# A change to a kernel

A Trainium2 kernel in raw Bass. Each change is traced through the code before it is run; then its result is given, and at the end why.

## The inputs

From the reference program:

~~~python
D_MODEL = 1024
BATCH = 1
SEQ = 512
DEPTH = 1
GRID_W = 64
N_HEADS = 8
HEAD_DIM = 64
ATTN_WIDTH = N_HEADS * HEAD_DIM
CONV_WIDTH = D_MODEL // 2
CONV_K = 3
WIN_ROWS_MAX = 8
WIN_COLS = 16
Q_COL_BLOCK = 16
KEY_COL_SPAN = 32
D_FF = 4 * D_MODEL
EPS = 1e-6
NEG_INF = -1e30
PROJ_SPLITS = [ATTN_WIDTH, ATTN_WIDTH, ATTN_WIDTH, CONV_WIDTH, CONV_WIDTH, CONV_WIDTH, D_MODEL]
PROJ_WIDTH = 3 * ATTN_WIDTH + 3 * CONV_WIDTH + 2 * D_MODEL
DEPTH_2 = 2
N_A_LAYERS = DEPTH_2 // 2
N_B_LAYERS = DEPTH_2 - N_A_LAYERS
D_FF_2 = 2816
RMS_EPS = 1e-6
RWKV_HEAD = 64
RWKV_HEADS = D_MODEL // RWKV_HEAD
DECAY_LORA = 64
AAA_LORA = 64
GATE_LORA = 128
GN_EPS = 64e-5
ATT_HEAD = 64
Q_HEADS = D_MODEL // ATT_HEAD
KV_HEADS = 4
GROUP = Q_HEADS // KV_HEADS
WINDOW = 128
BLOCK = 128
KV_WIDTH = KV_HEADS * ATT_HEAD
MASK_VALUE = -1e30
_drawn_inputs = setup_inputs
def setup_inputs(seed=0):
    out = dict(first_inputs(seed))
    for name, value in second_inputs(seed + 1).items():
        if name != "x":
            out[name + "_2"] = value
    return out
def setup_inputs(seed=0):
    import zlib
    import numpy as np
    out = dict(_drawn_inputs(seed))
    spreads = {}
    factors = {'q_norm_g': 8.0,
     'k_norm_g': 8.0,
     'rwkv_w1_2': 8.0,
     'rwkv_w2_2': 8.0,
     'rwkv_gn_b_2': 3.492,
     'attn_b_q_2': 8.0}
    for name, (base, spread) in spreads.items():
        noise = np.random.default_rng([zlib.crc32(name.encode()), seed]).standard_normal(out[name].shape)
        drawn = base * np.exp(spread * noise) if base else spread * noise
        out[name] = __import__('jax').numpy.asarray(drawn.astype(out[name].dtype))
    for name, factor in factors.items():
        out[name] = (out[name] * factor).astype(out[name].dtype)
    return out
~~~

## The kernel

This version passes the check below. Parts that the changes do not touch are left out, as marked.

~~~python
from contextlib import ExitStack
import numpy as np
from concourse import mybir
from concourse.alu_op_type import AluOpType as ALU
F32 = mybir.dt.float32
F32R = mybir.dt.float32r
ACT = mybir.ActivationFunctionType
AX_X = mybir.AxisListType.X
P = 128
T = 512
D = 1024
NT = D // P
# ... lines 13 to 37 left out
VEC = {}
# ... lines 39 to 43 left out
    VEC[_name] = _v
    _v += _k
NVEC = _v
# ... lines 47 to 77 left out
def scan_restart():
    return np.broadcast_to((np.arange(T) % CH != 0).astype(np.float32), (P, T)).copy()
NA_CLASS = (0, 1, 1, 2)
NA_KEY0 = (0, 8, 24, 32)
def na_tables():
# ... lines 83 to 87 left out
    for n, j in enumerate((0, 1, 3)):
# ... lines 89 to 101 left out
def build(nc, x_in, stream, vec_in, cst_in, spread_in, restart_in, bias_in, mask_in, swa_in,
          x_out):
    ctx = ExitStack()
    with ctx:
# ... lines 106 to 109 left out
        vecs = sb("vecs", [P, NVEC])
# ... lines 111 to 113 left out
        omu = sb("omu", [P, 48])
# ... lines 115 to 125 left out
        scratch = sb("scratch", [P, 4, T])
# ... lines 127 to 134 left out
        ps = ctx.enter_context(nc.psum_tensor("ps", [P, 8, 512], F32))
        spill = nc.dram_tensor("spill", [8, P, NT, T], F32).ap()
        R_, K_, V_, LW_, A_, G_, Y_, BON_ = range(8)
        S = {n: sem(n) for n in (
# ... lines 139 to 145 stand in the diff
            "t_made", "mix_made", "mix_hi", "mix_lo", "lora_mm", "lora_tanh", "lora_hi", "lora_lo", "lora_out", "lora_g_out", "spilled", "a_spilled",
            "v_spilled", "lw_loaded", "a_loaded", "r_loaded", "k_loaded", "v_loaded", "kk_sq", "kk_sum", "kk_max", "kk_root", "kk_recip",
            "cum_made", "kkc_made", "at_made", "grown_made", "inv_made", "rkw_made", "rk_made", "prep_done",
# ... lines 149 to 156 left out
        def vec(name, k=0):
            return vecs[:, VEC[name] + k:VEC[name] + k + 1]
        def pairs(t):
            return t[:, :, 0:T].rearrange("p (a b) t -> p a b t", b=2)
        def banks(a, n=2):
            return ps[:, a:a + n, :]
# ... lines 163 to 166 left out
        rows16b = scratch[0:16, 2, :]
# ... lines 168 to 176 left out
        LORA_AT = {out: n for n, out in enumerate(LORA_OUTS)}
# ... lines 178 to 184 left out
        def u_now(k):
            return ybuf[:, k, 1:T + 1]
# ... lines 187 to 194 left out
        vb_buf = scratch[:, 2, :].rearrange("p (b k) -> p b k", b=2)
        vt_buf = scratch[:, 3, :].rearrange("p (b a k) -> p b a k", b=2, a=2)
        NORMS = ["first", "mlp"]
        for f in range(4):
            NORMS += [f"ffn{f}_post"] if f == 2 else [f"ffn{f}_pre", f"ffn{f}_post"]
            if f == 0:
                NORMS += ["mixer0_pre", "mixer0_post"]
            if f == 1:
                NORMS += ["kv"]
            if f == 2:
                NORMS += ["mixer1_pre", "mixer1_post"]
        NORM = {n: i for i, n in enumerate(NORMS)}
        PRE = [n for n in NORMS if not n.endswith("post")]
        SPLIT_NO = {n: i for i, n in enumerate(n for n in PRE if n != "mixer0_pre")}
        POST_NO = {n: i for i, n in enumerate([n for n in NORMS if n.endswith("post")])}
        PRE_AFTER = {"mixer0_post": "ffn1_pre", "ffn1_post": "kv", "ffn2_post": "mixer1_pre", "mixer1_post": "ffn3_pre"}
        SPLIT_BY_POST = set(PRE_AFTER.values())
# ... lines 212 to 224 stand in the diff
                "ffn0_pre": "norm_g0", "ffn0_post": "norm_g1", "mixer0_pre": "norm_g2", "mixer0_post": "norm_g3",
                "ffn1_pre": "norm_g4", "ffn1_post": "norm_g5", "ffn2_pre": "norm_g6", "ffn2_post": "norm_g7",
                "mixer1_pre": "norm_g8", "mixer1_post": "norm_g9", "ffn3_pre": "norm_g10", "ffn3_post": "norm_g11"}
        PAIR_STEPS = {}
        made = 0
        for cn in range(4):
            PAIR_STEPS[f"mlp{cn}"] = made
            made += 4
        for f in range(4):
            for cn, n in enumerate(FFN_CHUNKS):
                PAIR_STEPS[f"ffn{f}_{cn}"] = made
                made += n // 2
# ... lines 237 to 242 left out
        IN_LW, IN_K, IN_R = scratch[:, 0, :], scratch[:, 1, :], scratch[:, 2, :]
# ... lines 244 to 252 left out
        def in_a(m):
            return scratch[:, 3, :] if m % 2 == 0 else work[:, 21, :]
# ... lines 255 to 370 left out
        def _(sp):
            sp.dma_start(vecs[:], vec_in).then_inc(S["vecs_loaded"], 16)
# ... lines 373 to 409 left out
        def _(pool):
# ... lines 411 to 423 left out
            def lo_by_halves(n, count):
# ... lines 425 to 429 left out
                pool.drain()
                pool.sem_inc(S["lo_made"], 1)
            def rwkv_pool():
                pool.wait_ge(S["v_spilled"], 64)
                for m in range(1, NT):
# ... lines 435 to 438 left out
                    pool.drain()
# ... lines 440 to 447 left out
                    tt(rw("dg", m).rearrange("p (n t) -> p n t", t=CH), c("eye").unsqueeze(1).broadcast_to([P, NCH, 64]),
                       grown[:, :, 64:65].broadcast_to([P, NCH, 64]), ALU.mult)
# ... lines 450 to 453 left out
                    pool.drain()
# ... lines 455 to 460 left out
            def gated(m):
# ... lines 462 to 464 left out
                tt(work[:, m, :], work[:, m, :], work[:, 8 + m, :], ALU.add)
                pool.drain()
# ... lines 467 to 486 left out
            for name, n in POST_NO.items():
                end = FIRST[AFTER_POST[name]] + 1 if name in AFTER_POST else SLABS - 1
# ... lines 489 to 497 left out
                done = end
                if name not in AFTER_POST:
                    lo(end, 1)
# ... lines 501 to 509 stand in the diff
            def slab_start(first, i, s):
                pe.wait_ge(S["lo_made"], i * 2 + (first + s + 1))
                if first or not isinstance(i, int):
# ... lines 513 to 547 left out
            def eager_out(key, first, kt):
                def pair_made(k):
# ... lines 550 to 552 left out
                    elif k % 2 == 0:
                        pe.wait_ge(banks_free[1], (first - kt) // 2 + k // 2 + 1)
                eager_slab(first, hid_hi, hid_lo, kt, pair_made)
            def pre_slabs(name, first, count, hi=act_hi, lo=act_lo):
                eager_slab(first, hi, lo, NT, lambda k: pe.wait_ge(S["ulo_made"], NT * SPLIT_NO[name] + k + 1))
                if name == "first":
                    pe.wait_ge(S["consts_loaded"], 16)
                slab(first, 0, 1, hi, lo, early=lambda: sums(name), middle=lambda: spread_rms(name))
                if count > 2:
                    slabs(first, count, hi, lo, begin=1)
            def post_slabs(name, first, hi, lo, kt=8, eager=None, begin=0):
                for i in range(begin, 2):
                    for s in range(2):
                        if eager is not None and i + s == 0:
# ... lines 567 to 573 stand in the diff
                sum_of(name, 7, False, True).then_inc(S["sum_mm"], 1)
                spread_rms(name)
                stay_warm(4, bank=1 if name in AFTER_POST else 3)
            def stay_warm(n, bank):
                for _ in range(n):
                    mm(ps[:, bank, :], c("ones"), cst[:, 0:512], start=True, stop=True)
            def wide_slab(first, s, hi, lo, k0):
                slab_start(first, 0, s)
                for m in range(4):
                    for k in range(4):
                        a = k * 512 + m * 128
                        wh, wl = w_hi[:, s, a:a + 128], w_lo[:, s, a:a + 128]
                        out = ps[:, 4 * s + m, :]
                        mm(out, wh, hi[:, k0 + k, :], start=(k == 0), stop=False)
                        mm(out, wh, lo[:, k0 + k, :], start=False, stop=False)
# ... lines 589 to 595 stand in the diff
                for t in range(4):
                    inst = mm(ps[:, 4, t:t + 1], squares(name)[:, k, 128 * t:128 * t + 128], c("mean", n=1),
                              start=(start and t == 0), stop=stop, skip_group_check=True)
                return inst
            def spread_rms(name):
                pe.wait_ge(S["rstd_made"], NORM[name] + 1)
                spread_column().then_inc(S["rstd_mm"], 1)
            def spread_column():
                for t in range(4):
                    inst = mm(ps[:, 5, 128 * t:128 * t + 128], small[:, 8 + t:9 + t].broadcast_to([P, 128]), c("ident"), start=True, stop=True)
                return inst
            def ffn(f):
                for cn, kt in enumerate(FFN_CHUNKS):
# ... lines 609 to 611 left out
                    else:
                        if cn == 0:
                            eager_slab(first, act_hi, act_lo, NT, lambda k: pe.wait_ge(S["ulo2_made"], k + 1))
# ... lines 615 to 621 left out
            def attention(a, q_of, k_of, v_of):
                g0, steps = 16 * a, STEPS[a]
                for t in range(steps + 4):
                    if a == 1 and t == 3:
                        pe.wait_ge(banks_free[1], FIRST["o2"] // 2)
                    if t < steps:
                        if t >= 2:
                            pe.wait_ge(S["at_added"], g0 + t - 1)
                        elif a == 1:
                            pe.wait_ge(S["at_sink"], t + 1)
                        for h in range(2):
                            out = ps[:, SCORE_BANKS[t % 2] + h, :]
                            for part, keys in enumerate(k_of(t, h)):
# ... lines 635 to 637 left out
                        if t < 4:
                            stay_warm(1, bank=5 if a else 4)
# ... lines 640 to 744 left out
            def out_products(s, k, begin=False, end=False):
                pe.wait_ge(S["gn_lo"], SPLITS.index(k) + 1)
# ... lines 747 to 749 left out
            def output_step(kind, k):
                pe.wait_ge(S["gn_lo"], SPLITS.index(k) + 1)
# ... lines 752 to 757 left out
            def rwkv_pe(begin, end):
                seen = {}
                def made(name, count):
# ... lines 761 to 823 left out
            def qk_sums():
                for n, pair in enumerate((0, 2, 1, 3)):
# ... lines 826 to 862 left out
            for cn in range(4):
                if cn == 0:
                    pre_slabs("mlp", FIRST["mlp_in0"], 4)
                else:
# ... lines 867 to 875 stand in the diff
            slab(FIRST["r"], 0, 1, act_hi, act_lo)
            slabs(FIRST["r"], 4, act_hi, act_lo, begin=1)
            n = FIRST["lora"]
            pe.wait_ge(S["lo_made"], n + 1)
            pe.wait_ge(banks_free[0], n // 2)
            for kind, col in enumerate((0, 0, 128)):
# ... lines 882 to 898 left out
            for at, (kind, m) in enumerate(LORA_OUTS):
# ... lines 900 to 921 left out
            stay_warm(6, bank=7)
# ... lines 923 to 953 left out
        def _(act):
            af = nc.scalar.activation
            def hi_next(first, i, s):
# ... lines 957 to 959 left out
                nc.scalar.copy(w_hi[:, 1 - s, :], w_raw[:, 1 - s, :]).then_inc(S["hi_made"], 1)
# ... lines 961 to 986 left out
            def square_of_x(name, n):
                af(square_pair(name, n), pairs(x)[:, n], ACT.Square).then_inc(S["sq_made"], 1)
            def root(name):
                halved = name.startswith("ffn") and name.endswith("post")
                act.wait_ge(S["sum_mm"], NORM[name] + 1)
# ... lines 992 to 997 stand in the diff
            def pre(name, free, x_ready):
                act.wait_ge(S["slab_mm"], free)
                for k in range(NT):
                    x_ready(k)
                    dst = hid_hi if name == "kv" else act_hi
                    af(dst[:, k, :], x[:, k, :], ACT.Copy, scale=vec(GAIN[name], k)).then_inc(S["uhi_made"], 1)
                    if k % 2:
                        square_of_x(name, k // 2)
            def second_hi():
                for k in range(NT):
# ... lines 1008 to 1017 stand in the diff
            def hid_half(key, i, s, pair=None):
                act.wait_ge(S["prod_made"], i + (PAIR_STEPS[key] + 1) if pair is None else i * 2 + (PAIR_STEPS[key] + s + 1))
                nc.scalar.copy(pairs(hid_hi)[:, i if pair is None else pair], banks(2 * s)).then_inc(S["hid_hi_made"], 1)
            def post_slabs(name, first, head=None, second=True):
                for n in range(3):
# ... lines 1023 to 1027 left out
                    af(square_pair(name, n), pairs(ybuf)[:, n], ACT.Square).then_inc(S["sq_made"], 1)
# ... lines 1029 to 1032 left out
                af(squares(name)[:, 6, :], ybuf[:, 6, 0:T], ACT.Square).then_inc(S["half_sq"], 1)
                n = first + 5
                if name in WEIGHTS_EARLY:
                    act.wait_ge(raw_loaded[1], (n // 2 + 1) * 16)
                    act.wait_ge(S["slab_mm"], n - 1)
                    nc.scalar.copy(w_hi[:, 1, 0:1024], w_raw[:, 1, 0:1024]).then_inc(S["hi_half"], 1)
                act.wait_ge(banks_free[1], first // 2 + 2)
                af(squares(name)[:, 7, :], ybuf[:, 7, 0:T], ACT.Square).then_inc(S["sq_made"], 1)
                if name in WEIGHTS_EARLY:
                    nc.scalar.copy(w_hi[:, 1, 1024:2048], w_raw[:, 1, 1024:2048]).then_inc(S["hi_made"], 1)
                root(name)
            def ffn(f, free=None, x_ready=None):
                if f != 2:
                    pre(f"ffn{f}_pre", free, x_ready)
                for cn, n in enumerate(FFN_CHUNKS):
                    first = FIRST[f"ffn{f}_in{cn}"]
                    key = f"ffn{f}_{cn}"
                    def silu(i):
                        act.wait_ge(S["gate_scaled"], i + (GATE_STEPS[key] + 1))
                        af(banks(0), banks(0), ACT.Silu).then_inc(S["gate_made"], 1)
# ... lines 1053 to 1069 left out
            def attention(a):
                g0, steps = 16 * a, STEPS[a]
                for t in range(steps + 3):
                    if a == 0 and 3 <= t <= steps + 2:
# ... lines 1074 to 1077 left out
                        nc.scalar.copy(vt_buf[:, u % 2, :, :], ps[:, 5, 0:256].rearrange("p (a k) -> p a k", a=2)).then_inc(S["at_vtok"], 1)
                    if 3 <= t <= steps + 2:
# ... lines 1080 to 1083 left out
                        nc.scalar.copy(pt_buf[:, u % 2, :, :, :],
# ... lines 1085 to 1089 left out
                        for h in range(2):
                            p = p_buf[:, t % 4, h, 0:KEYS[a]]
                            inst = af(p, p, ACT.Exp, bias=tiny(NEG_MAX, t)[:, h:h + 1], accum_out=tiny(SUM, t)[:, h:h + 1])
                        inst.then_inc(S["at_exp"], 1)
# ... lines 1094 to 1101 stand in the diff
                if k:
                    act.wait_ge(S["mix_made"], NT * j + k)
                    nc.scalar.copy(MIX_TO[j][0][:, k - 1, :], mix_bank(NT * j + k - 1)).then_inc(S["mix_hi"], 1)
            def rwkv_act():
                norm_of_x("mixer0_pre", x_after("ffn0_post"))
                r0, n0, k0 = FIRST["r"], FIRST["lora"], FIRST["k"]
# ... lines 1108 to 1113 stand in the diff
                hi_next(r0, 0, 1)
                keep(r0, work, 0)
                for k in range(NT + 1):
# ... lines 1117 to 1134 left out
                nc.scalar.copy(lora_hidden(0), ps[0:64, 0, :]).then_inc(S["lora_hi"], 1)
                nc.scalar.copy(lora_hidden(1), ps[64:128, 1, :]).then_inc(S["lora_hi"], 1)
# ... lines 1137 to 1139 left out
                nc.scalar.copy(lora_hidden(2), ps[:, 2, :]).then_inc(S["lora_hi"], 1)
                act.wait_ge(S["spilled"], 16)
                for k in range(NT + 1):
                    for kind in range(2) if k < NT else ():
                        act.wait_ge(S["lora_mm"], 3 + LORA_AT[kind, k])
                        af(work[:, 8 * kind + k, :], lora_bank(kind, k), ACT.Sigmoid, bias=vec(("w0", "a0")[kind], k)).then_inc(S["lora_out"], 1)
# ... lines 1146 to 1170 left out
                for n in range(4):
                    i, s = divmod(n, 2)
                    hi_next(FIRST["v"], i, s)
                    if n == 0:
                        for m in range(NT):
                            af(work[:, m, :], work[:, 8 + m, :], ACT.Square, scale=vec("k_k", m)).then_inc(S["kk_sq"], 1)
# ... lines 1177 to 1191 left out
                    nc.scalar.copy(pairs(v_tiles)[:, n], banks(2 * s)).then_inc(banks_free[s], 1)
                    act.wait_ge(banks_free[s], FIRST["v"] // 2 + i + 1)
                    act.dma_start(pairs(spill[V_])[:, n], pairs(v_tiles)[:, n]).then_inc(S["v_spilled"], 16)
# ... lines 1195 to 1197 left out
            def keys(m):
# ... lines 1199 to 1201 left out
                af(kkc, IN_K, ACT.Copy, scale=vec("k_k", m)).then_inc(S["kkc_made"], 1)
                act.wait_ge(S["a_loaded"], 16 * (m + 1))
                af(rw("K", m), in_a(m), ACT.Identity, scale=vec("k_a", m), bias=oma[:, m:m + 1]).then_inc(S["at_made"], 1)
# ... lines 1205 to 1209 left out
            def rwkv_act_jobs():
                for kind, m in ORDER:
                    if kind == "LY0":
                        act.wait_ge(S["job_mm"], JOB[kind, m])
                        af(rk_sums, c("blk1"), ACT.Copy, scale=vec("r_k", m)).then_inc(S["rkw_made"], 1)
# ... lines 1215 to 1230 left out
                    if kind == ("gq" if m < NT - 1 else "scale"):
                        act.wait_ge(S["dve_jobs"], OUT["bonus", m][1])
                        af(work[:, 8 + m, :], work[:, 8 + m, :], ACT.Identity, bias=vec("gn_b", m)).then_inc(S["gn_affine"], 1)
                    if kind == "split":
                        act.wait_ge(S["gn_gated"], m + 1)
                        act.wait_ge(S["dve_jobs"], OUT["Q", NT - 2][1])
                        nc.scalar.copy(hid_hi[:, m, :], work[:, m, :]).then_inc(S["gn_hi"], 1)
# ... lines 1238 to 1255 left out
            act.wait_ge(S["spare_set"], 1)
            act.wait_ge(S["vecs_loaded"], 16)
            act.wait_ge(raw_loaded[0], 16)
            nc.scalar.copy(w_hi[:, 0, :], w_raw[:, 0, :]).then_inc(S["hi_made"], 1)
            for k in range(NT):
                if k % 4 == 0:
                    act.wait_ge(S["x2_loaded"] if k else S["x_loaded"], 16)
                af(act_hi[:, k, :], x[:, k, :], ACT.Copy, scale=vec(GAIN["first"], k)).then_inc(S["uhi_made"], 1)
# ... lines 1264 to 1269 left out
            def square_qk(i, s):
                for n in (s, 2 + s):
                    act.wait_ge(banks_free[s], 4 + n // 2)
                    af(pairs(area)[:, 8 + n // 2 * 4 + s], pairs(work)[:, n], ACT.Square).then_inc(S["qk_sq"], 1)
# ... lines 1274 to 1282 left out
            def branch(i, s, dst):
                nc.scalar.copy(dst[:, 4 * s:4 * s + 4], ps[:, 4 * s:4 * s + 4, :]).then_inc(banks_free[s], 1)
            slabs(FIRST["conv_branch"], 2, lambda i, s: branch(i, s, work))
            slabs(FIRST["attn_branch"], 2, lambda i, s: branch(i, s, ybuf[:, :, 0:T]))
            def gates(i, s):
                act.wait_ge(banks_free[s], i + (FIRST["gates"] // 2 + 1))
                af(scratch[:, 0:2, :], scratch[:, 0:2, :], ACT.Sigmoid).then_inc(S["sig_made"], 1)
            def gates_and_hi(i, s):
                gates(i + 2, s)
                act.wait_ge(S["tile_made"], i * 2 + (s + 1))
                nc.scalar.copy(pairs(hid_hi)[:, i * 2 + s], pairs(ybuf)[:, i * 2 + s]).then_inc(S["merged_hi"], 1)
# ... lines 1294 to 1321 left out
            nc.scalar.copy(work[:, 16:18, :], ps[:, 4:6, :]).then_inc(S["vtok_out"], 1)
            attention(1)
            for k in range(NT):
                act.wait_ge(S["at_osb"], STEPS[0] + STEPS[1])
                nc.scalar.copy(act_hi[:, k, :], work[:, k, :]).then_inc(S["merged_hi"], 1)
            post_slabs("mixer1_post", FIRST["o2"])
            ffn(3, FIRST["ffn3_in0"], x_after("mixer1_post"))
            for k in (1, 3, 4):
                act.wait_ge(S["x_made"], T_BEFORE["ffn3_post"] + k + 1)
                first = k // 2 * 2
                act.dma_start(x_out[:, first:k + 1], x[:, first:k + 1, :]).then_inc(S["out_stored"], 16)
            for k in (5, 7):
                act.wait_ge(S["x_end"], k - 4)
# ... lines 1335 to 1338 left out
        def _(dve):
            tt = nc.vector.tensor_tensor
            stt = nc.vector.scalar_tensor_tensor
            ts = nc.vector.tensor_scalar
            copy = nc.vector.tensor_copy
            def add_squares(name, n):
                dve.drain()
                dve.wait_ge(S["sq_made"], 4 * NORM[name] + n + 1)
                to = banks(6) if n < 3 else pairs(squares(name))[:, 0]
                return tt(to, banks(6), square_pair(name, n), ALU.add)
            def norm(name, added=False, beside=lambda part: None):
                r = NORM[name]
                if not added:
                    for n in range(1, 4):
                        inst = add_squares(name, n)
                    inst.then_inc(S["sq_added"], 1)
                beside(0)
                dve.wait_ge(S["root_made"], r + 1)
                nc.vector.reciprocal(small[:, 8:12], small[:, 4:8]).then_inc(S["rstd_made"], 1)
                beside(1)
                dve.wait_ge(S["rstd_mm"], r + 1)
            def lo_of_x(name, k):
                dve.wait_ge(S["uhi_made"], NT * SPLIT_NO[name] + k + 1)
                hi, lo = (hid_hi, hid_lo) if name == "kv" else (act_hi, act_lo)
                stt(out=lo[:, k, :], in0=x[:, k, :], scalar=vec(GAIN[name], k), in1=hi[:, k, :].bitcast(F32),
                    op0=ALU.mult, op1=ALU.subtract).then_inc(S["ulo_made"], 1)
            def pre(name):
# ... lines 1366 to 1368 left out
                def second_lo(part):
                    for k in range(4 * part, 4 * part + 4):
                        dve.wait_ge(S["uhi2_made"], k + 1)
                        stt(out=act_lo[:, k, :], in0=x[:, k, :], scalar=vec(GAIN["ffn2_pre"], k), in1=act_hi[:, k, :].bitcast(F32),
                            op0=ALU.mult, op1=ALU.subtract).then_inc(S["ulo2_made"], 1)
                if name == "kv":
                    norm(name, beside=second_lo)
                else:
                    norm(name)
                keep_rms()
            def keep_rms():
                copy(scratch[:, 3, :], ps[:, 5, :])
                dve.drain()
            def post_slabs(name, first, body):
                for n in range(3):
                    dve.wait_ge(S["slab_mm"], first + n + 1)
                    body(slice(2 * n, 2 * n + 2), banks(2 * (n % 2))).then_inc(banks_free[n % 2], 1)
# ... lines 1386 to 1388 left out
                body(slice(6, 7), banks(2, 1)).then_inc(S["half_out"], 1)
                sq = squares(name)
                dve.wait_ge(S["sq_made"], 4 * NORM[name] + 3)
                dve.drain()
                tt(sq[:, 1, :], ps[:, 7, :], sq[:, 5, :], ALU.add)
                tt(ps[:, 6, :], ps[:, 6, :], sq[:, 4, :], ALU.add)
                dve.drain()
                dve.wait_ge(S["half_sq"], POST_NO[name] + 1)
                tt(sq[:, 0, :], ps[:, 6, :], sq[:, 6, :], ALU.add).then_inc(S["sq_added"], 1)
                dve.wait_ge(S["slab_mm"], first + 4)
                body(slice(7, 8), banks(3, 1)).then_inc(banks_free[1], 1)
            def post(name):
                norm(name, added=True)
                for k in range(NT + 3):
                    if k >= 5 and k < NT and name not in AFTER_POST:
                        stt(out=ps[:, k - 5, :], in0=ybuf[:, k, 0:T], scalar=vec(GAIN[name], k), in1=ps[:, 5, :],
# ... lines 1405 to 1411 stand in the diff
                        tt(x[:, k, :], beside, x[:, k, :], ALU.add).then_inc(S["x_beside"], 1)
                    elif k < NT:
                        stt(out=work[:, k, :], in0=ybuf[:, k, 0:T], scalar=vec(GAIN[name], k), in1=ps[:, 5, :],
                            op0=ALU.mult, op1=ALU.mult).then_inc(S["t_scaled"], 1)
                    if k >= 3 and name in PRE_AFTER:
                        lo_of_x(PRE_AFTER[name], k - 3)
            rms2 = scratch[:, 3, :].unsqueeze(1).broadcast_to([P, 2, T])
# ... lines 1419 to 1423 left out
            def scaled(dst, s):
                return tt(dst, banks(2 * s), rms2, ALU.mult)
            def add_to(acc):
                def body(i, s):
                    a = pairs(acc)[:, i * 2 + s]
                    tt(a, banks(2 * s), a, ALU.add).then_inc(banks_free[s], 1)
                return body
            def ffn(f):
                if f != 2:
                    pre(f"ffn{f}_pre")
                for cn, n in enumerate(FFN_CHUNKS):
                    first, key = FIRST[f"ffn{f}_in{cn}"], f"ffn{f}_{cn}"
                    with dve.Fori(0, n // 2) as i:
                        dve.drain()
                        dve.wait_ge(S["slab_mm"], i * 2 + (first + 1))
                        scaled(banks(0), 0).then_inc(S["gate_scaled"], 1)
                        dve.wait_ge(S["gate_made"], i + (GATE_STEPS[key] + 1))
                        scaled(work[:, 8:10, :], 0).then_inc(banks_free[0], 1)
                        dve.drain()
                        dve.wait_ge(S["slab_mm"], i * 2 + (first + 2))
                        tt(banks(2), banks(2), work[:, 8:10, :], ALU.mult).then_inc(S["prod_made"], 1)
                        dve.wait_ge(S["hid_hi_made"], i + (PAIR_STEPS[key] + 1))
                        tt(pairs(hid_lo)[:, i], banks(2), pairs(hid_hi)[:, i].bitcast(F32), ALU.subtract).then_inc(banks_free[1], 1)
                    first += n
                    if cn == 0:
                        slabs(first, 4, lambda i, s: copy(pairs(ybuf)[:, i * 2 + s], banks(2 * s)).then_inc(banks_free[s], 1))
                    elif cn == 1:
                        slabs(first, 4, add_to(ybuf))
                    else:
                        post_slabs(f"ffn{f}_post", first, lambda at, p: tt(ybuf[:, at, 0:T], p, ybuf[:, at, 0:T], ALU.add))
                post(f"ffn{f}_post")
            def attention(a, heads_bias):
                g0, steps = 16 * a, STEPS[a]
                def sinks_of(t):
                    b = SCORE_BANKS[t % 2]
                    return copy(ps[:, b:b + 2, 256:257], sinks[:, 2 * (t // 4):2 * (t // 4) + 2].unsqueeze(2))
# ... lines 1460 to 1462 left out
                for t in range(steps + 4):
                    if t < steps:
# ... lines 1465 to 1467 left out
                        for h in range(2):
                            inst = nc.vector.tensor_tensor_reduce(p_buf[:, t % 4, h, 0:KEYS[a]], ps[:, SCORE_BANKS[t % 2] + h, 0:KEYS[a]],
                                                                  heads_bias(t)[:, h, :], 1.0, 2 * MASKED, ALU.add, ALU.max,
                                                                  tiny(MAX, t)[:, h:h + 1])
                        if a == 1 and t + 2 < steps and (t + 2) % 4 < 2:
                            dve.drain()
                            inst = sinks_of(t + 2)
                        inst.then_inc(S["at_added"], 1)
                        dve.drain()
                        if t >= 2:
                            dve.wait_ge(S["at_exp"], g0 + t - 1)
                        ts(tiny(NEG_MAX, t), tiny(MAX, t), -1.0, None, ALU.mult).then_inc(S["at_max"], 1)
# ... lines 1480 to 1485 left out
                    if t >= 4:
                        u = t - 4
                        tile, j = divmod(u, 4)
                        dve.wait_ge(S["at_o"], g0 + u + 1)
# ... lines 1490 to 1502 stand in the diff
                    tt(lora_hidden(kind, 1), ps[a:b, kind, :], lora_hidden(kind).bitcast(F32), ALU.subtract).then_inc(S["lora_lo"], 1)
                u_of(0)
                u_of(1)
                for j in range(6):
                    hi, lo = MIX_TO[j]
                    for k in range(NT + 1):
                        e = NT * j + k
                        if k < NT:
# ... lines 1511 to 1518 stand in the diff
                            tt(lo[:, k - 1, :], mix_bank(e - 1), hi[:, k - 1, :].bitcast(F32), ALU.subtract).then_inc(S["mix_lo"], 1)
                        if j == 4 and k:
                            m = k - 1
                            if m < NT - 1:
# ... lines 1523 to 1525 left out
                            copy(area[:, 8 + m, :], lora_bank(2, m)).then_inc(S["lora_g_out"] if m < NT - 1 else banks_free[1], 1)
# ... lines 1527 to 1536 left out
                ts(rows16, ps[0:16, 7, :], 1e-24, None, ALU.max).then_inc(S["kk_max"], 1)
# ... lines 1538 to 1541 left out
                post_slabs("mixer0_post", FIRST["rwkv_o"], lambda at, p: copy(ybuf[:, at, 0:T], p))
# ... lines 1543 to 1545 left out
            def mask(name):
                return c(name).unsqueeze(1).broadcast_to([P, NCH, 64])
            def mask4(name):
                return c(name).unsqueeze(1).unsqueeze(1).broadcast_to([P, 2, 2, 64])
            def scan(m):
# ... lines 1551 to 1553 left out
                nc.vector.tensor_tensor_scan(cum, restart, IN_LW, 0.0, ALU.mult, ALU.add).then_inc(S["cum_made"], 1)
            def products_0():
# ... lines 1556 to 1559 left out
                dve.drain()
# ... lines 1561 to 1565 left out
                tt(chunks(rw("dg", 0)), mask("eye"), grown[:, :, 64:65].broadcast_to([P, NCH, 64]), ALU.mult)
                dve.wait_ge(S["job_mm"], JOB["spread", 0])
                tt(kkc, kkc, ps[:, BANK["spread", 0], :], ALU.mult).then_inc(S["dve_jobs"], 1)
                dve.drain()
                tt(b, kkc, in_a(0), ALU.mult)
                tt(chunks(rw("KK", 0)), chunks(kkc), grown[:, :, 0:64], ALU.mult)
                dve.drain()
                tt(b, b, cum, ALU.mult).then_inc(S["prep_done"], 1)
            def rwkv_dve_jobs():
                dve.wait_ge(S["v_spilled"], 64)
                for kind, m in ORDER[1:]:
# ... lines 1577 to 1596 left out
                    if kind == "split":
                        dve.wait_ge(S["gn_hi"], SPLITS.index(m) + 1)
# ... lines 1599 to 1601 left out
                    if kind == "gs":
                        if m:
                            dve.wait_ge(S["gn_root"], m)
                        ts(gn_var, ps[:, 7, 128:136], GN_EPS, None, ALU.add).then_inc(S["dve_jobs"], 1)
# ... lines 1606 to 1615 left out
                    if kind in RESULTS:
                        for part in results_of(kind):
# ... lines 1618 to 1623 left out
                            if part == "KabT1":
                                dve.drain()
# ... lines 1626 to 1631 left out
                    if kind == "gx":
                        w = work[:, m, :]
                        if m == NT - 1:
                            dve.drain()
                            inst = tt(w, w, p, ALU.mult)
                            dve.drain()
                            tt(w, w, work[:, 8 + m, :], ALU.add).then_inc(S["gn_gated"], 1)
# ... lines 1639 to 1642 left out
                    elif kind == "X":
                        tt(chunks(rw("X", m)), chunks(p), mask("first"), ALU.mult)
                        dve.drain()
# ... lines 1646 to 1669 left out
            nc.vector.memset(spare[:, 0:2], 1.0).then_inc(S["spare_set"], 1)
# ... lines 1671 to 1676 left out
            for s in range(2):
                dve.wait_ge(S["slab_mm"], 1 + s)
                scaled(pairs(ybuf)[:, s], s).then_inc(banks_free[s], 1)
# ... lines 1680 to 1684 left out
            for s in range(2):
                dve.wait_ge(S["slab_mm"], 5 + s)
                z = ybuf[:, 4 + 2 * s:6 + 2 * s, 1:T + 1]
                scaled(scratch[:, 0:2, :], s).then_inc(banks_free[s], 1)
                dve.drain()
                tt(z, scratch[:, 0:2, :], z, ALU.mult)
                dve.drain()
            def conv(j):
                z = ybuf[:, 4 + j, :]
                ts(area[:, 16 + j, :], z[:, 0:T], vec("conv_w", j), None, ALU.mult)
                dve.drain()
                for n in (1, 2):
                    stt(out=area[:, 16 + j, :], in0=z[:, n:n + T], scalar=vec("conv_w", 4 * n + j), in1=area[:, 16 + j, :],
                        op0=ALU.mult, op1=ALU.add)
                    dve.drain()
            def qk_pair(n):
                dve.wait_ge(S["slab_mm"], 7 + n)
                scaled(pairs(work)[:, n], n % 2).then_inc(banks_free[n % 2], 1)
# ... lines 1703 to 1708 left out
            dve.drain()
            copy(hid_hi[:, 4:8, :], area[:, 16:20, :])
            dve.drain()
# ... lines 1712 to 1715 left out
            def v_pair(s):
                dve.wait_ge(S["slab_mm"], 11 + s)
                scaled(pairs(work)[:, 4 + s], s).then_inc(banks_free[s], 1)
            dve.wait_ge(S["qk_sum"], 1)
            dve.drain()
            ts(rows16, ps[0:16, 4, :], 1 / 64, EPS, ALU.mult, ALU.add).then_inc(S["qk_mean"], 1)
# ... lines 1722 to 1724 left out
            for j in range(8):
# ... lines 1726 to 1728 left out
                if j < 4:
# ... lines 1730 to 1732 left out
                    dve.drain()
# ... lines 1734 to 1746 left out
            dve.drain()
# ... lines 1748 to 1755 left out
            for n, acc in enumerate((ybuf, work)):
                with dve.Fori(0, 2) as i:
                    for s in range(2):
                        dve.drain()
                        dve.wait_ge(S["slab_mm"], i * 2 + (n0 + 4 * n + s + 1))
                        scaled(scratch[:, 0:2, :], s).then_inc(banks_free[s], 1)
# ... lines 1762 to 1764 left out
                        if n == 1:
                            dve.drain()
                            tt(y, y, a, ALU.add).then_inc(S["tile_made"], 1)
                            dve.wait_ge(S["merged_hi"], i * 2 + (s + 1))
                            tt(pairs(hid_lo)[:, i * 2 + s], y, pairs(hid_hi)[:, i * 2 + s].bitcast(F32), ALU.subtract).then_inc(S["merged_made"], 1)
            slabs(FIRST["w_o"], 4, add_to(x))
            pre("mlp")
            for cn in range(4):
                def relu2(i, s):
                    stt(out=work[:, 8:10, :], in0=banks(2 * s), scalar=0.0, in1=rms2, op0=ALU.max, op1=ALU.mult)
                    dve.drain()
                    tt(banks(2 * s), banks(2 * s), work[:, 8:10, :], ALU.mult)
                    dve.drain()
                    scaled(banks(2 * s), s).then_inc(S["prod_made"], 1)
# ... lines 1779 to 1781 left out
                    dve.drain()
# ... lines 1783 to 1788 left out
            def biased(dst, b, s):
                scaled(dst, s)
                dve.drain()
                return tt(dst, dst, b.unsqueeze(2).broadcast_to([P, 2, T]), ALU.add)
            for s in range(2):
                dve.wait_ge(S["slab_mm"], FIRST["kv"] + s + 1)
                at = VEC["b_kv"] + 2 * s
                biased(work[:, 20 + 2 * s:22 + 2 * s, :], vecs[:, at:at + 2], s).then_inc(banks_free[s], 1)
            ffn(2)
            pre("mixer1_pre")
            with dve.Fori(0, 2) as i:
                for s in range(2):
# ... lines 1801 to 1803 left out
                    dve.drain()
                    b = b_q8[:].rearrange("p (a b) -> p a b", b=2)[:, i * 2 + s]
                    tt(q, q, b.unsqueeze(2).broadcast_to([P, 2, T]), ALU.add).then_inc(banks_free[s], 1)
# ... lines 1807 to 1887 left out
~~~

## The check

Each version is built for the chip and then run in the instruction-level simulator with its race detector on. The run must end, and the outputs must be finite and agree with the reference within bounds. A version can fail by a data race, a semaphore race, a deadlock, NaN or inf, wrong values, a read of memory that it has not written, or a refusal by the build. The simulator fills memory that was never written with NaN and refuses most reads of bytes that still belong to an earlier tile.

## Change 1, to the kernel above

~~~diff
--- before.py
+++ after.py
@@ -139,7 +139,7 @@
             "vecs_loaded", "consts_loaded", "x_loaded", "x2_loaded", "bias_loaded", "spread_loaded", "swa_loaded", "out_stored",
             "raw0_loaded", "raw1_loaded", "hi_made", "lo_made", "slab_mm", "banks0_free", "banks1_free",
             "half_mm", "half_out", "half_sq", "hi_half", "sq_made", "sq_added", "sum_mm", "root_made", "rstd_made", "rstd_mm", "grstd_mm",
-            "u_made", "uhi_made", "ulo_made", "uhi2_made", "ulo2_made", "t_scaled", "x_made", "x_end", "x_beside", "spare_set",
+            "u_made", "rms_kept", "u_beside", "uhi_made", "ulo_made", "uhi2_made", "ulo2_made", "t_scaled", "x_made", "x_end", "x_beside", "spare_set",
             "gate_scaled", "gate_made", "prod_made", "hid_hi_made", "sig_made", "tile_made", "merged_hi", "merged_made", "branch_made", "conv_done",
             "qk_sq", "qk_sum", "qk_mean", "qk_root", "qk_recip", "qk_bcast", "qk_done",
             "at_s", "at_added", "at_max", "at_exp", "at_recip", "at_p", "at_pt", "at_ptsb", "at_vblk", "at_vt", "at_vtok", "at_o", "at_osb", "at_sink", "vtok_mm", "vtok_out",
@@ -212,13 +212,15 @@
         def squares(name):
             return work[:, 0:8, :] if name == "first" else work[:, 12:20, :]
         def square_pair(name, n):
-            return pairs(squares(name))[:, n] if n else banks(6)
+            return pairs(squares(name))[:, n] if n or name == "mixer0_pre" else banks(6)
         WEIGHTS_EARLY = {n: i for i, n in enumerate(PRE_AFTER)}
+        HALVED = ("ffn0_post",) + tuple(PRE_AFTER)
+        ADDED_NO = {n: i for i, n in enumerate(n for n in NORMS if n != "mixer0_pre")}
         T_BEFORE = {}
         made = 0
         for n in POST_NO:
             T_BEFORE[n] = made
-            made += NT // 2 if n in PRE_AFTER else NT
+            made += NT // 2 if n in HALVED else NT
         AFTER_POST = {"ffn0_post": "r", "mixer0_post": "ffn1_in0", "ffn1_post": "kv", "ffn2_post": "q2",
                       "mixer1_post": "ffn3_in0"}
         GAIN = {"first": "norm1_g", "mlp": "norm2_g", "kv": "kv_norm_g",
@@ -501,9 +503,13 @@
                 if name in WEIGHTS_EARLY:
                     lo_by_halves(end, WEIGHTS_EARLY[name] + 1)
                     done = end + 1
-                for k in range(0, NT, 2) if name in PRE_AFTER else range(NT if name in AFTER_POST else 5):
-                    pool.wait_ge(S["t_scaled"], T_BEFORE[name] + (k // 2 if name in PRE_AFTER else k) + 1)
+                for k in range(0, NT, 2) if name in HALVED else range(5):
+                    pool.wait_ge(S["t_scaled"], T_BEFORE[name] + (k // 2 if name in HALVED else k) + 1)
                     tt(x[:, k, :], x[:, k, :], work[:, k, :], ALU.add).then_inc(S["x_made"], 1)
+                if name == "ffn0_post":
+                    pool.wait_ge(S["rms_kept"], 1)
+                    for k in range(2, NT):
+                        tt(u_now(k), x[:, k, :], scratch[:, 3, :], ALU.mult).then_inc(S["u_beside"], 1)
         @block.tensor
         def _(pe):
             mm = nc.tensor.matmul
@@ -567,7 +573,7 @@
                             eager()
                         else:
                             slab(first, i, s, hi, lo, kt=kt, half=S["half_mm"] if i + s == 2 else None)
-                pe.wait_ge(S["sq_added"], NORM[name] + 1)
+                pe.wait_ge(S["sq_added"], ADDED_NO[name] + 1)
                 sum_of(name, 0, True, False)
                 sum_of(name, 1, False, False)
                 pe.wait_ge(S["sq_made"], 4 * NORM[name] + 4)
@@ -589,7 +595,7 @@
                         inst = mm(out, wl, hi[:, k0 + k, :], start=False, stop=(k == 3))
                 inst.then_inc(S["slab_mm"], 1)
             def sums(name):
-                pe.wait_ge(S["sq_added"], NORM[name] + 1)
+                pe.wait_ge(S["sq_added"], ADDED_NO[name] + 1)
                 sum_of(name, 0, True, False)
                 sum_of(name, 1, False, True).then_inc(S["sum_mm"], 1)
             def sum_of(name, k, start, stop):
@@ -867,9 +873,13 @@
                     slabs(FIRST[f"mlp_in{cn}"], 4, act_hi, act_lo)
                 out_slabs(f"mlp{cn}", FIRST[f"mlp_out{cn}"], 8)
             ffn(0)
-            sums("mixer0_pre")
+            for n in range(4):
+                pe.wait_ge(S["sq_made"], 4 * NORM["mixer0_pre"] + n + 1)
+                sum_of("mixer0_pre", 2 * n, n == 0, False)
+                inst = sum_of("mixer0_pre", 2 * n + 1, False, n == 3)
+            inst.then_inc(S["sum_mm"], 1)
             spread_rms("mixer0_pre")
-            stay_warm(4, bank=2)
+            stay_warm(2, bank=2)
             def mixed(j):
                 return lambda k: pe.wait_ge(S["mix_lo"], NT * j + k + 1)
             eager_slab(FIRST["r"], act_hi, act_lo, NT, mixed(0))
@@ -992,6 +1002,7 @@
                 af(small[:, 4:8], ps[:, 4, 0:4], ACT.Sqrt, bias=eps[:, halved:halved + 1], scale=4.0 if halved else 1.0).then_inc(S["root_made"], 1)
             def norm_of_x(name, x_ready):
                 for n in range(4):
+                    x_ready(2 * n)
                     x_ready(2 * n + 1)
                     square_of_x(name, n)
                 root(name)
@@ -1008,10 +1019,10 @@
                     af(act_hi[:, k, :], x[:, k, :], ACT.Copy, scale=vec(GAIN["ffn2_pre"], k)).then_inc(S["uhi2_made"], 1)
             def x_after(name):
                 def ready(k):
-                    if name in PRE_AFTER and k % 2:
-                        act.wait_ge(S["x_beside"], NT // 2 * WEIGHTS_EARLY[name] + k // 2 + 1)
+                    if k % 2:
+                        act.wait_ge(S["x_beside"], NT // 2 * HALVED.index(name) + k // 2 + 1)
                     else:
-                        act.wait_ge(S["x_made"], T_BEFORE[name] + (k // 2 if name in PRE_AFTER else k) + 1)
+                        act.wait_ge(S["x_made"], T_BEFORE[name] + k // 2 + 1)
                 return ready
             def x_after_slabs(first):
                 return lambda k: act.wait_ge(banks_free[k // 2 % 2], first // 2 + k // 4 + 1)
@@ -1094,8 +1105,10 @@
             def mix(j, k):
                 if k < NT:
                     e = NT * j + k
-                    if j == 0:
+                    if j == 0 and k < 2:
                         act.wait_ge(S["u_made"], k + 1)
+                    elif j == 0:
+                        act.wait_ge(S["u_beside"], k - 1)
                     if e >= 3:
                         act.wait_ge(S["mix_lo"], e - 2)
                     af(mix_bank(e), u_now(k), ACT.Copy, scale=omu[:, NT * MIX[j] + k:NT * MIX[j] + k + 1]).then_inc(S["t_made"], 1)
@@ -1108,6 +1121,8 @@
                 def keep(n, tiles, pair):
                     act.wait_ge(S["slab_mm"], n + 1)
                     nc.scalar.copy(pairs(tiles)[:, pair], banks(2 * (n % 2))).then_inc(banks_free[n % 2], 1)
+                act.wait_ge(S["rstd_mm"], NORM["mixer0_pre"] + 1)
+                nc.scalar.copy(scratch[:, 3, :], ps[:, 5, :]).then_inc(S["rms_kept"], 1)
                 hi_next(r0, 0, 0)
                 for k in range(NT + 1):
                     mix(0, k)
@@ -1405,7 +1420,7 @@
                             op0=ALU.mult, op1=ALU.mult)
                         dve.drain()
                         tt(x[:, k, :], ps[:, k - 5, :], x[:, k, :], ALU.add).then_inc(S["x_end"], 1)
-                    elif k < NT and k % 2 and name in PRE_AFTER:
+                    elif k < NT and k % 2 and name in HALVED:
                         beside = ps[:, 2 + k // 2 % 2, :]
                         stt(out=beside, in0=ybuf[:, k, 0:T], scalar=vec(GAIN[name], k), in1=ps[:, 5, :], op0=ALU.mult, op1=ALU.mult)
                         dve.drain()
@@ -1490,13 +1505,19 @@
                         copy(work[:, tile, 128 * j:128 * j + 128], ps[:, 3, 0:128]).then_inc(S["at_osb"], 1)
             def rwkv_dve():
                 dve.drain()
-                ts(omu[:], vecs[:, VEC["mu0"]:VEC["mu0"] + 48], -1.0, 1.0, ALU.mult, ALU.add)
+                mus = vecs[:, VEC["mu0"]:VEC["mu0"] + 48]
+                ts(omu[:], mus, -1.0, 1.0, ALU.mult, ALU.add)
                 ts(oma[:], vecs[:, VEC["k_a"]:VEC["k_a"] + 8], -1.0, 1.0, ALU.mult, ALU.add)
-                norm("mixer0_pre")
+                dve.drain()
+                gains = vecs[:, VEC["norm_g2"]:VEC["norm_g2"] + 8].unsqueeze(1).broadcast_to([P, 6, 8])
+                for to in (omu[:], mus):
+                    to = to.rearrange("p (j k) -> p j k", k=8)
+                    tt(to, to, gains, ALU.mult)
+                dve.drain()
+                norm("mixer0_pre", added=True)
                 nc.vector.memset(ybuf[:, :, 0:1], 0.0)
                 def u_of(k):
-                    stt(out=u_now(k), in0=x[:, k, :], scalar=vec(GAIN["mixer0_pre"], k), in1=ps[:, 5, :],
-                        op0=ALU.mult, op1=ALU.mult).then_inc(S["u_made"], 1)
+                    tt(u_now(k), x[:, k, :], ps[:, 5, :], ALU.mult).then_inc(S["u_made"], 1)
                 def hidden_lo(kind):
                     a, b = LORA_ROWS[kind]
                     dve.wait_ge(S["lora_hi"], kind + 1)
@@ -1511,8 +1532,6 @@
                             dve.wait_ge(S["t_made"], e + 1)
                             stt(out=mix_bank(e), in0=ybuf[:, k, 0:T], scalar=vec(f"mu{MIX[j]}", k), in1=mix_bank(e),
                                 op0=ALU.mult, op1=ALU.add).then_inc(S["mix_made"], 1)
-                        if j == 0 and k + 2 < NT:
-                            u_of(k + 2)
                         if k:
                             dve.wait_ge(S["mix_hi"], e)
                             dve.wait_ge(S["mix_made"], e)
~~~

### Trace

1. Hunks in order.
- Semaphores `rms_kept` and `u_beside` are added.
- `square_pair` for `mixer0_pre`, n=0 moves from PSUM banks 6-7 to work[12:14].
- `HALVED` and `ADDED_NO` are added; `T_BEFORE` counts 4 for `ffn0_post`.
- Pool: even-tile adds follow `HALVED`; after `ffn0_post` it makes u tiles 2..7 from x and scratch[3].
- PE: `sq_added` targets are renumbered; `mixer0_pre` sums eight square tiles directly into bank 4; warm-up is 2 matmuls in bank 2.
- ACT: `norm_of_x` waits for both tiles; `x_after` uses `HALVED`; `mix` waits `u_beside`; a copy of bank 5 to scratch[3].
- DVE: odd tiles of `ffn0_post` go through banks 2/3; gains fold into `omu` and the mu columns; `u_of` loses its gain and runs only for k=0,1.

2. Semaphore counts for x. `HALVED` is (ffn0_post, mixer0_post, ffn1_post, ffn2_post, mixer1_post), which is `POST_NO` order without `ffn3_post`. For `ffn0_post`, DVE increments `t_scaled` at k=0,2,4,6, and Pool waits T_BEFORE+1..+4 and increments `x_made` four times. DVE increments `x_beside` at k=1,3,5,7, values 1..4; the next post gives 5..8, and ACT waits 4*HALVED.index+k//2+1. The only post outside `HALVED` is `ffn3_post`, so Pool's `range(5)` meets its five scaled tiles, and the output waits T_BEFORE+2,4,5. These agree.

3. `sq_added` after dropping one norm. DVE calls `norm("mixer0_pre", added=True)`, so no increment occurs; `ADDED_NO` omits exactly that name. PE instead waits `sq_made` 4*NORM+n+1 for n=0..3, the ACT counts. Every printed `sq_added` wait is renumbered. No shortage follows.

4. Square tiles and bank 4. Could ACT overwrite work[12:14] while PE still reads the `ffn0_post` squares there? ACT passed `root("ffn0_post")`, which waits `sum_mm`, after PE's reads. Bank 4: ACT's Sqrt read precedes its own `sq_made` increments, and PE starts after them. `start` is true only for k=0, t=0; it clears the bank's bits, as the Trainium skill's PSUM page describes, so columns 1..3 overwrite and the later seven tiles accumulate. k=7 has stop and increments `sum_mm` once. The sum covers all eight tiles, closed.

5. DVE odd tiles in banks 2 and 3: k=1 uses bank 2, k=3 bank 3, k=5 bank 2, k=7 bank 3. Their prior readers are DVE's own bodies. PE meanwhile warms bank 1 and sums into bank 4; the bank 2 warm-up follows `rstd_made`, which DVE raises after its post. A drain stands between stt and tt. No collision here.

6. Gain fold. `omu` is 1-mu over 48 columns, a drain follows, then both `omu` and `mus` are viewed [P,6,8] and multiplied by norm_g2 broadcast over six. The mix is gain*(1-mu)*u+gain*mu*u_prev, equal to the old value. ACT reads `omu` after `u_made`, later in DVE order and past a drain. No other printed line reads the mu columns. Values hold.

7. Pool's u tiles. Writers of x: even tiles Pool, odd tiles DVE; ACT waited for both kinds in `norm_of_x` before `rms_kept`, so Pool's wait covers them. Writes to ybuf[k,1:513]: the DVE post reads precede `rstd_made`, thence `rstd_mm`, thence `rms_kept`. DVE's memset touches column 0 only. Consumer ACT at k=2 waits `u_beside` 1, at k=7 waits 6; Pool increments six times. DVE's mix reads wait `t_made`, which follows. Later DMA loads into scratch[3] are not all printed, but `a` depends on the mixes, hence on all six products.

8. Deadlock question: Pool now sits on `rms_kept` before its next weight splits. PE reaches `spread_rms("mixer0_pre")` without any new slab; ACT copies before `hi_next`; DVE needs only `root_made`. The chain completes, so Pool resumes.

9. scratch[3] write by ACT: old readers of `rms2` are DVE's ffn0 products, before `rstd_made`. Ordered.

10. Bank 5 reads. After PE's `spread_column().then_inc(S["rstd_mm"], 1)`, ACT runs `act.wait_ge(S["rstd_mm"], ...)` and `nc.scalar.copy(scratch[:, 3, :], ps[:, 5, :])`. DVE waits for the same count in `norm`, then does a small memset and `tt(u_now(k), x[:, k, :], ps[:, 5, :], ALU.mult)` for k=0 and 1. Does anything order the two engines? `beside` is empty; ACT's `rms_kept` is waited only by Pool; DVE's `u_made` is waited by ACT only in `mix`, after the copy. So nothing orders them, both released by one increment, each sweeping 512 columns of bank 5 on all 128 partitions. The Trainium skill's PSUM page counts ScalarE-read with VectorE-read on one bank and quadrant as a collision, raising an error and corrupting reads. The printed ACT/DVE handoffs such as `hid_hi_made` and `mix_hi` keep the two apart on one bank; before this change only DVE read bank 5 here.

11. Other operand checks: Pool operands are all SBUF; the DVE products have one PSUM input; shapes [P,512] match.

12. Weighing: counts, gain algebra, u handoff and slots close. The open item is the unordered pair of bank 5 reads, which overlaps on the plain schedule. Being read against read, it is a fault only if bank conflicts between readers are checked; values would otherwise be right. The forecast is a bank conflict, with notable uncertainty.

Verdict before the run: it fails with a data race (chance of passing: 45 in 100).

### Result

The version failed with a data race.

~~~text
PsumBankConflict: PSUM bank conflict (core 0): Activation READ(ps) and the earlier DVE READ(ps) both use PSUM bank 5, partitions 0-31, and nothing orders them: the earlier instruction is DVE instruction #401 and engine Activation is only synchronized with DVE instructions through #398.
Prior Instruction I-18218 : DVE TensorTensor out=[dt.float32@ybuf_set+515:[[4112, 128], [1, 512]]] in=[dt.float32@x_res_set+512:[[4096, 128], [1, 512]], dt.float32@ps_set+2560:[[4096, 128], [1, 512]]] op=AluOpType.mult  update:S[u_made]++1
Current Instruction I-15320 : ACT TensorCopy wait:S[rstd_mm]>=5 out=[dt.float32@scratch_set+1536:[[2048, 128], [1, 512]]] in=[dt.float32@ps_set+2560:[[4096, 128], [1, 512]]]  update:S[rms_kept]++1
~~~

## Trying a fix

Step 10 found this. DVE #401 is one of the `u_of` products reading `ps[:, 5, :]`; I-15320 is the new `rms_kept` copy, released by `rstd_mm` at 5. Its wait must also cover both `u_made` increments; no other printed bank 5 reader has this slip.

~~~diff
--- before.py
+++ after.py
@@ -1123,4 +1123,5 @@
                     nc.scalar.copy(pairs(tiles)[:, pair], banks(2 * (n % 2))).then_inc(banks_free[n % 2], 1)
                 act.wait_ge(S["rstd_mm"], NORM["mixer0_pre"] + 1)
+                act.wait_ge(S["u_made"], 2)
                 nc.scalar.copy(scratch[:, 3, :], ps[:, 5, :]).then_inc(S["rms_kept"], 1)
                 hi_next(r0, 0, 0)
~~~

`u_of(0)` and `u_of(1)` bring `u_made` to 2 and need only `rstd_mm`, so the copy starts after both reads and no cycle arises: DVE's first wait on ACT, for `t_made`, comes later. The waits in `mix` for 1 and 2 still hold, and Pool is released by the same count. The risk is a second fault hidden by this one, in left-out bank choices or in later uses of `scratch[:, 3, :]`; steps 2 to 9 make it small. Chance of passing: 87 in 100.

The patched version passed the check.

The run confirms that ACT's wait for `u_made` at 2 removes the conflict and that no second fault follows under the check; the patched version was not run on a chip. The patch cures the fault. It gives up the overlap of ACT's copy with both `u_of` products. DVE's first wait on ACT in `rwkv_dve` is in fact for `root_made`, inside `norm`, and not for `t_made`; ACT raises that count before the copy, so there is still no cycle. A DVE wait for `rms_kept` before `u_of(0)` is another place for the order. The left-out lines passed in this version as they stand.

## Why change 1 failed

The deciding rule, in the message and in the Trainium skill's PSUM page, is that two engines may not access one bank and quadrant unordered, reads against reads included. Before the change DVE made all eight `u_of` products itself, so its queue alone kept these reads apart.

A chip is exposed too: that page measured ScalarE-read with VectorE-read raising `PSUM_COLLISION`, with mostly wrong data read.

The trace in hindsight. Step 10 decided it and holds: it found that no semaphore separates the two engines' bank 5 reads.

Step 12 is false for a chip where it says "it is a fault only if bank conflicts between readers are checked; values would otherwise be right". The PSUM page measured such reads colliding on the chip and returning wrong data, as step 10 had itself cited.

The result settles the doubt whether the simulator objects to read against read: it does. The patched version supports the counts of steps 2, 3 and 7 under the check. Step 7's remark on later loads into `scratch[:, 3, :]` rested partly on left-out lines.

To carry over. When a change moves or adds an access to a PSUM bank on another engine, look for an order, through one semaphore or a chain of them, between it and every other engine's access to the same 32-partition quadrant of that bank, reads included; a shared wait on the producer orders neither reader against the other.
